# A change to a kernel

A Trainium2 kernel in raw Bass for eight cores. Each change is traced through the code before it is run; then its result is given, and at the end why.

## The inputs

From the reference program:

~~~python
D_MODEL = 1024
BATCH = 1
SEQ = 512
DEPTH = 1
MEM_LEN = 256
MLA_HEADS = 8
MLA_NOPE_DIM = 64
MLA_ROPE_DIM = 32
MLA_V_DIM = 64
MLA_Q_LORA = 384
MLA_KV_LORA = 256
FOX_HEADS = 8
FOX_HEAD_DIM = 64
MEM_HEADS = 4
MEM_HEAD_DIM = 128
N_BRANCHES = 3
D_FF = 2816
BLOCK_Q = 128
ROPE_THETA = 10000.0
LN_EPS = 1e-5
RMS_EPS = 1e-6
DEEPNORM_ALPHA = (2.0 * DEPTH) ** 0.25
DEEPNORM_BETA = (8.0 * DEPTH) ** -0.25
MLA_W = MLA_HEADS * MLA_V_DIM
FOX_W = FOX_HEADS * FOX_HEAD_DIM
MEM_W = MEM_HEADS * MEM_HEAD_DIM
IN_COLS = MLA_Q_LORA + MLA_KV_LORA + MLA_ROPE_DIM + 3 * FOX_W + FOX_HEADS + MEM_W + N_BRANCHES * D_MODEL
kernel_name = "hybrid_mla_fox_memxattn_macaron_deepnorm"
_drawn_inputs = setup_inputs
def setup_inputs(seed: int = 0) -> dict:
    key = jax.random.key(seed)
    ks = jax.random.split(key, 32)
    L = DEPTH
    def nrm(k, shape, scale):
        return jax.random.normal(k, shape, jnp.float32) * scale
    x = nrm(ks[0], (BATCH, SEQ, D_MODEL), 1.0)
    mem = nrm(ks[1], (BATCH, MEM_LEN, D_MODEL), 1.0)
    start = jax.random.randint(ks[2], (BATCH, 1), 0, 1024, dtype=jnp.int32)
    positions = (start + jnp.arange(SEQ, dtype=jnp.int32)[None, :]).astype(jnp.int32)
    return {
        "x": x,
        "mem": mem,
        "positions": positions,
        "ln1_g": 1.0 + nrm(ks[3], (L, D_MODEL), 0.02),
        "ln1_b": nrm(ks[4], (L, D_MODEL), 0.02),
        "ffn1_w_in": nrm(ks[5], (L, D_MODEL, 2 * D_FF), D_MODEL ** -0.5),
        "ffn1_w_down": nrm(ks[6], (L, D_FF, D_MODEL), D_FF ** -0.5 * DEEPNORM_BETA),
        "w_in": nrm(ks[7], (L, D_MODEL, IN_COLS), D_MODEL ** -0.5),
        "b_gate": nrm(ks[8], (L, N_BRANCHES * D_MODEL), 0.01),
        "mla_q_norm": 1.0 + nrm(ks[9], (L, MLA_Q_LORA), 0.02),
        "mla_w_uq": nrm(ks[10], (L, MLA_Q_LORA, MLA_HEADS * (MLA_NOPE_DIM + MLA_ROPE_DIM)), MLA_Q_LORA ** -0.5),
        "mla_kv_norm": 1.0 + nrm(ks[11], (L, MLA_KV_LORA), 0.02),
        "mla_w_ukv": nrm(ks[12], (L, MLA_KV_LORA, MLA_HEADS * (MLA_NOPE_DIM + MLA_V_DIM)), MLA_KV_LORA ** -0.5),
        "fox_b_f": 2.0 + nrm(ks[13], (L, FOX_HEADS), 0.5),
        "mem_w_kv": nrm(ks[14], (L, D_MODEL, 2 * MEM_W), D_MODEL ** -0.5),
        "w_br_mla": nrm(ks[15], (L, MLA_W, D_MODEL), MLA_W ** -0.5),
        "w_br_fox": nrm(ks[16], (L, FOX_W, D_MODEL), FOX_W ** -0.5),
        "w_br_mem": nrm(ks[17], (L, MEM_W, D_MODEL), MEM_W ** -0.5),
        "w_out": nrm(ks[18], (L, D_MODEL, D_MODEL), D_MODEL ** -0.5 * DEEPNORM_BETA),
        "ln2_g": 1.0 + nrm(ks[19], (L, D_MODEL), 0.02),
        "ln2_b": nrm(ks[20], (L, D_MODEL), 0.02),
        "ffn2_w_in": nrm(ks[21], (L, D_MODEL, 2 * D_FF), D_MODEL ** -0.5),
        "ffn2_w_down": nrm(ks[22], (L, D_FF, D_MODEL), D_FF ** -0.5 * DEEPNORM_BETA),
        "ln3_g": 1.0 + nrm(ks[23], (L, D_MODEL), 0.02),
        "ln3_b": nrm(ks[24], (L, D_MODEL), 0.02),
    }
def setup_inputs(seed=0):
    import zlib
    import numpy as np
    out = dict(_drawn_inputs(seed))
    spreads = {}
    factors = {'ln1_g': 2.942,
     'b_gate': 34.779,
     'mla_q_norm': 8.0,
     'mla_kv_norm': 8.0,
     'fox_b_f': 3.046,
     'ln2_g': 2.806,
     'ln2_b': 2.919,
     'ln3_g': 8.443,
     'ln3_b': 8.278}
    for name, (base, spread) in spreads.items():
        noise = np.random.default_rng([zlib.crc32(name.encode()), seed]).standard_normal(out[name].shape)
        drawn = base * np.exp(spread * noise) if base else spread * noise
        out[name] = __import__('jax').numpy.asarray(drawn.astype(out[name].dtype))
    for name, factor in factors.items():
        out[name] = (out[name] * factor).astype(out[name].dtype)
    return out
~~~

## The kernel

This version passes the check below. Parts that the changes do not touch are left out, as marked.

~~~python
from contextlib import ExitStack
import numpy as np
import concourse.bass as bass
from concourse import mybir
F32 = mybir.dt.float32
F32R = mybir.dt.float32r
I32 = mybir.dt.int32
ALU = mybir.AluOpType
ACT = mybir.ActivationFunctionType
AX = mybir.AxisListType
CORES = 8
P = 128
S, D, M = 512, 1024, 256
OWN = S // CORES
KD = D // P
NT = S // P
FF = 2816
NF = FF // P
HEADS, MEM_HEADS = 8, 4
NOPE, ROPE, DV = 64, 32, 64
QK_MLA = NOPE + ROPE
QL, KVL = 384, 256
KQ, KKV = QL // P, KVL // P
FOX_W = 512
ALPHA = 2.0 ** 0.25
LN_EPS, RMS_EPS = 1e-5, 1e-6
NEG = -1e30
NB = 512
CONSTS = 3 * P + OWN + 8
COLUMN_HALVES = [slice(0, NB // 2), slice(NB // 2, NB)]
LOW, HIGH = slice(0, OWN), slice(OWN, P)
C_CQ = 0
C_CKV = QL
C_KPE = QL + KVL
C_FQ = C_KPE + ROPE
C_FK = C_FQ + FOX_W
C_FV = C_FK + FOX_W
C_FLOG = C_FV + FOX_W
C_MQ = C_FLOG + HEADS
C_GATE = C_MQ + 512
UP2_HALF = FF // 2
UP2_CHUNKS = [min(NB, UP2_HALF - j) for j in range(0, UP2_HALF, NB)]
GATE_ORDER = (2, 0, 1)
RING = 4
PAIRS = [("mem", 0), ("mem", 1)] + [("mla", p) for p in range(4)] + [("fox", p) for p in range(4)]
STEPS = ["cq", "mq", "turn2", "g0_0", "mqF", "turn3", "g0_1", "fq", "ckv0", "cqF", "ckv1", "ssq", "fqF", "kf", "ssk", "L0", "uq", "L1",
         "g1_0", "T0", "uqF", "V0", "T1", "g1_1", "V1", "uK0", "uK1", "uK2", "uK3", "uV0", "uV1", "uV2", "uV3",
         "L2", "g2_0", "T2", "L3", "fk0", "V2", "T3", "L4", "g2_1", "V3", "T4", "L5", "fk1", "V4", "T5", "br0",
         "V5", "fk2", "fk3", "fv_0", "L6", "fv_1", "T6", "L7", "fv_2", "L8", "T7", "fv_3", "L9", "V6", "T8", "br1",
         "T9", "V7", "V8", "V9", "br2"]
PREPARE = {"turn3": "ckv1", "ckv0": "kf", "T0": "uK0", "uV3": "fk0", "L4": "fk1", "L5": "fk2", "T5": "fk3", "fk2": "fv_0", "fk3": "fv_1",
           "L6": "fv_2", "L7": "fv_3"}
STEP_BLOCKS = {"cq": 4, "mq": 4, "ckv0": 1, "ckv1": 1, "kf": 1, "fq": 4, "uq": KQ, "uK0": KKV}
STEP_BLOCKS |= {f"fk{j}": 1 for j in range(4)} | {f"fv_{j}": 1 for j in range(4)} | {f"br{i}": 4 for i in range(3)}
STEP_BLOCKS |= {f"g{i}_{h}": 4 for i in range(3) for h in range(2)}
BLOCK_ORDER = ([("up1", 2 * NF), ("dn1", NF), ("mk", 4), ("mv", 4)]
               + [(st, STEP_BLOCKS[st]) for st in STEPS if st in STEP_BLOCKS] + [("out", KD)]
               + [(f"{ab}{j}", KD) for j in range(len(UP2_CHUNKS)) for ab in "ab"] + [("dn2", NF)])
B, BLOCKS = {}, 0
for _name, _count in BLOCK_ORDER:
    B[_name] = BLOCKS
    BLOCKS += _count
COUNT = dict(BLOCK_ORDER)
def blocks_of(name):
    return range(B[name], B[name] + COUNT[name])
MEM_AFTER = 4
FROM, USED, USES = [], {}, {}
def use(name, blocks):
    USED[name], USES[name] = len(FROM), len(blocks)
    FROM.extend(blocks)
for _f in range(NF):
    use(f"up{_f}", [B["up1"] + 2 * _f, B["up1"] + 2 * _f + 1])
# ... lines 73 to 79 left out
def uses_of(name):
    return range(USED[name], USED[name] + USES[name])
def last_of(name):
    return USED[name] + USES[name] - 1
WIDTH = {}
# ... lines 85 to 87 left out
SPLIT = [n for name in USED for n in uses_of(name)
         if name in ("dn1", "uK0", "kf") or name[:3] in ("ckv", "fv_") or name[:2] in ("up", "mk", "mv", "fk")]
GROUPS = []
# ... lines 91 to 100 left out
BANK = {g: i % 4 for i, g in enumerate(GROUPS)}
BY_VECTOR = {g for g in GROUPS if g in ("cqF", "fv3") or g[:2] in ("uV", "br") or g[0] in "gb"}
def ordinals(names):
    return {g: i + 1 for i, g in enumerate(names)}
EMPTIED = (ordinals([g for g in GROUPS if g in BY_VECTOR])
           | ordinals([g for g in GROUPS if g not in BY_VECTOR and g not in ("out", "dn2")]))
NO_BLOCK = ordinals([g for g in GROUPS if g in ("cqF", "mqF", "ssq", "ssk", "fqF", "uqF")
                     or g[:2] == "uK" or g in ("uV0", "uV1", "uV2", "fv0", "fv1", "fv2")])
def shape_constants():
# ... lines 110 to 113 left out
    c[:, 2 * P + OWN:3 * P + OWN] = 0.5 * np.tile(np.eye(OWN), (2, 2))
# ... lines 115 to 125 left out
def causal_constants(core):
    token = (np.arange(S) + OWN * core) % S
    query = OWN * core + np.arange(P) % OWN
    mask = np.where(token[None, :] <= query[:, None], 0.0, NEG).astype(np.float32)
    seen = (token < OWN * (core + 1)).astype(np.float32)
    return mask, seen
def layer_program(nc, xT, x, memT, positions, weights, consts, mask_in, seen_in, ones_in, gate_bias, q_norm, kv_norm,
                  forget_bias, ln1_g, ln1_b, ln2_g, ln2_b, ln3_g, ln3_b, out):
    with ExitStack() as ctx:
        base = (nc.sbuf_base + 31) // 32 * 32
        limit = nc.sbuf_usable_end
        ctx.enter_context(nc.sbuf_tensor("arena", [P, (limit - base - 64) // 4], F32))
        def at(name, shape, dt, kb):
            size = 4
            for s in shape[1:]:
                size *= s
            offset = int(kb * 1024)
            assert base + offset + size <= limit, (name, base + offset + size, limit)
            return nc.alloc_sbuf_tensor_at(name, shape, dt, offset=base + offset)
        h = at("h", [P, NF, S], F32, 32)
        xstage = at("xstage", [P, KD, S], F32, 32)
# ... lines 147 to 151 left out
        xhi = at("xhi", [P, KD, S], F32R, 80)
        xlo = at("xlo", [P, KD, S], F32R, 96)
# ... lines 154 to 156 left out
        X = at("X", [P, NT, D], F32, 80)
# ... lines 158 to 220 left out
        x3 = at("x3", [P, NB], F32, 144)
        mT = at("merged_turned", [P, KD, OWN], F32, 148)
        x2T = at("x2_turned", [P, KD, OWN], F32, 150)
        hT = at("hidden_turned", [P, NF, OWN], F32, 32)
        ua = at("ua", [P, 2, NB], F32, 38)
        hid = at("hid", [P, 2, NB], F32, 42)
        raw_at = {f"s{i}": 183.75 + 4 * i for i in range(6)} | {f"r{i}": 16 + 4 * i for i in range(4)}
        raw_at |= {f"q{i}": 4 * ((i + 2) % 4) for i in range(4)} | {f"e{i}": 159 + 4 * i for i in range(6)}
        raw_at |= {f"x{i}": 48 + 4 * i for i in range(8)} | {f"a{i}": 84 + 4 * i for i in range(6)}
        raw_at |= {f"m{i}": 140 + 4 * i for i in range(2)} | {f"p{i}": 114 + 4 * i for i in range(2)}
        raw_at |= {f"k{i}": 40 + 4 * i for i in range(2)} | {"v0": 122, "u0": 128}
        RAW = {k: at(f"raw_{k}", [P, 1024], F32, o) for k, o in raw_at.items()}
        LO = {k: at(f"wlo_{k}", [P, 1024], F32R, o) for k, o in raw_at.items()}
        HI = [at(f"whi_{i}", [P, 1024], F32R, o) for i, o in enumerate((0, 4, 8, 12, 116, 120, 124))]
        K_FREE, V_FREE = USED["cq"] + 1, USED["cq"] + 15
        A_FIRST, K_LAST = USED["cq"] + 24, USED["g1_0"]
        E_FREE, A_FREE, X_FREE, P_FREE = USED["uK0"] + 24, USED["uK0"] + 34, USED["fv_3"] + 24, USED["a2"]
        def named(letter, count, first=0):
            return [f"{letter}{i}" for i in range(first, count)]
        def raw_places(n):
            places = named("s", 6) + named("r", 4)
            if n < USED["cq"] or n >= E_FREE:
                places += named("e", 6)
            elif n < USED["ckv0"]:
                places += named("e", 4)
            if K_FREE <= n < K_LAST:
# ... lines 247 to 261 left out
            if n >= A_FREE:
                places += named("a", 6)
            for j in range(4):
                if n >= X_FREE + 2 * j:
                    places += [f"x{j}", f"x{4 + j}"]
            if n >= X_FREE + 8:
                places += named("q", 4, 2)
            return places
        def oldest(choice, taken, since):
            last = {c: max([m for m, p in taken.items() if p == c and m >= since(c)], default=-1) for c in choice}
            best = min(choice, key=lambda c: last[c])
            return best, last[best]
        FIRST = 4
        again = {"e": E_FREE, "a": A_FREE}
        raw_place, raw_before, raw_lap = {}, {}, {}
        for n in range(len(FROM)):
            raw_place[n], raw_before[n] = oldest(raw_places(n), raw_place,
                                                 lambda c: again.get(c[0], 0) if n >= USED["uK0"] else 0)
            raw_lap[n] = sum(raw_place[m] == raw_place[n] for m in range(FIRST, n + 1))
        hi_place, hi_before = {}, {}
        for n in SPLIT:
            if n < FIRST - 1:
                hi_place[n], hi_before[n] = 4 + n, -1
            else:
                hi_place[n], hi_before[n] = oldest(range(4 if n < USED["cq"] else 2), hi_place, lambda c: 0)
        ps = ctx.enter_context(nc.psum_tensor("ps", [P, 8, NB], F32))
        def sem(name):
            return ctx.enter_context(nc.semaphore(name))
        w_raw = {c: sem(f"w_raw_{c}") for c in RAW}
        w_hi, w_lo_pool, w_lo_vec, w_used = sem("w_hi"), sem("w_lo_pool"), sem("w_lo_vec"), sem("w_used")
        x_in = [sem(f"x_in{k}") for k in range(KD)]
        xt_in = [sem(f"xt_in{t}") for t in range(NT)]
        c_in, k_in, mem_in = sem("c_in"), sem("k_in"), sem("mem_in")
        ln1_in, ln2_in, ln3_in = sem("ln1_in"), sem("ln2_in"), sem("ln3_in")
        tab_in, f_rows, y_out = sem("tab_in"), sem("f_rows"), sem("y_out")
        gb_in = [sem(f"gb_in{i}") for i in range(3)]
        x_hi, x_lo, zeroed = sem("x_hi"), sem("x_lo"), sem("zeroed")
        first_in = [sem(f"first_in{i}") for i in range(4 * FIRST)]
        first_hi, first_lo = sem("first_hi"), sem("first_lo")
        silu_done, h_done, hs_hi, hs_lo = sem("silu_done"), sem("h_done"), sem("hs_hi"), sem("hs_lo")
        mT_hi, mT_lo = sem("mT_hi"), sem("mT_lo")
        y_done, ln_v, ln_sd = sem("y_done"), sem("ln_v"), sem("ln_sd")
        t_done, t_hi, t_lo = sem("t_done"), sem("t_hi"), sem("t_lo")
        mem_ev = sem("mem_ev")
        grp_done, ev_act, ev_vec = sem("grp_done"), sem("ev_act"), sem("ev_vec")
        rms_v, cq_n = sem("rms_v"), sem("cq_n")
        ck_v, ck_n, ck_hi, ck_lo = sem("ck_v"), sem("ck_n"), sem("ck_hi"), sem("ck_lo")
        tab_v, tab_s, fg_s, fg_v, rot = (sem(n) for n in ("tab_v", "tab_s", "fg_s", "fg_v", "rot"))
        k_rope = sem("k_rope")
        s_done, masked, mx_done, ex_done = sem("s_done"), sem("masked"), sem("mx_done"), sem("ex_done")
# ... lines 312 to 319 left out
        low_by_pool = {n: n < USED["cq"] for n in SPLIT}
        lows = {n: sum(low_by_pool[m] == low_by_pool[n] for m in SPLIT[FIRST:] if m <= n) for n in SPLIT[FIRST:]}
        highs = ordinals(SPLIT[FIRST:])
        def wait_raw(eng, n):
            eng.wait_ge(w_raw[raw_place[n]], 16 * raw_lap[n])
        def wait_low(eng, n):
            eng.wait_ge(w_lo_pool if low_by_pool[n] else w_lo_vec, lows[n])
        def wait_group(eng, g):
            if g in NO_BLOCK:
                eng.wait_ge(grp_done, NO_BLOCK[g])
            else:
                name = {"uV3": "uK0", "fv3": "fv_3"}.get(g, g + "_1" if g[0] == "g" else g)
                eng.wait_ge(w_used, last_of(name) + 1)
        def wait_emptied(eng, g):
            if g == "out":
                eng.wait_ge(n2_v, 5)
            else:
                eng.wait_ge(ev_vec if g in BY_VECTOR else ev_act, EMPTIED[g])
        def raw_of(n):
            return RAW[raw_place[n]][:, 0:WIDTH.get(n, 1024)]
        def parts_of(n):
            return HI[hi_place[n]], LO[raw_place[n]]
        def pieces_after(k):
            first = {0: 0, 1: FIRST, 3: 2 * FIRST, 5: 3 * FIRST}
            return range(first[k], first[k] + FIRST) if k in first else ()
        def piece_columns(i):
            return slice(i // FIRST * 256, (i // FIRST + 1) * 256)
        def piece_of(place, i):
            return place[raw_place[i % FIRST]][:, piece_columns(i)]
        def turned(t):
            return ps[:, 2 * t:2 * t + 2, :].rearrange("p a (k m) -> p (a k) m", m=P)
        def pair_keys(kind):
            return M if kind == "mem" else S
        VALUES_BANK = {len(PAIRS) - 3: 5, len(PAIRS) - 1: 4}
        def values_bank(a):
            return VALUES_BANK.get(a, 7)
        blk = ctx.enter_context(nc.Block())
        @blk.sync
        def _(sp):
            def load(n):
                if n == K_FREE:
                    sp.wait_ge(hs_lo, 8)
                    sp.dma_start(lng[:], ln1_g.partition_broadcast(P)).then_inc(ln1_in, 16)
                    sp.dma_start(lnb[:], ln1_b.partition_broadcast(P)).then_inc(ln1_in, 16)
                elif n == V_FREE:
                    sp.wait_ge(w_used, last_of("dn1") + 1)
                elif n == A_FIRST:
                    sp.wait_ge(t_done, NT)
                elif n == E_FREE:
                    sp.wait_ge(pv_done, 2)
                    wait_emptied(sp, "uV3")
                    sp.wait_ge(rot, 8)
                    sp.wait_ge(f_rows, 16 * 4)
                    sp.wait_ge(k_rope, 16)
                elif n == A_FREE:
                    sp.wait_ge(pv_done, 6)
                elif n in range(X_FREE, X_FREE + 8, 2):
                    sp.wait_ge(w_used, USED["fv_0"] + (n - X_FREE) // 2 + 1)
                elif n == X_FREE + 8:
                    sp.wait_ge(w_used, last_of("fv_3") + 1)
                elif n == P_FREE:
                    sp.wait_ge(pv_done, len(PAIRS))
                if raw_before[n] >= 0:
                    sp.wait_ge(w_used, raw_before[n] + 1)
                sp.dma_start(raw_of(n), weights[FROM[n], :, 0:WIDTH.get(n, 1024)]).then_inc(w_raw[raw_place[n]], 16)
            xk = xT.rearrange("(k p) n -> k p n", p=P)
            for k in range(KD):
                sp.dma_start(xstage[:, k, :], xk[k]).then_inc(x_in[k], 16)
                for i in pieces_after(k) if k else ():
                    sp.dma_start(piece_of(RAW, i), weights[FROM[i % FIRST], :, piece_columns(i)]).then_inc(first_in[i], 16)
            for n in range(FIRST, 9):
                load(n)
            sp.dma_start(cst[:], consts).then_inc(c_in, 16)
            sp.dma_start(mask[:], mask_in).then_inc(k_in, 16)
            with nc.allow_non_contiguous_dma(reason="small per-feature parameters"):
                sp.dma_start(params[:, 0:KQ], q_norm.rearrange("(c p) -> p c", p=P)).then_inc(k_in, 16)
                sp.dma_start(params[:, KQ:KQ + KKV], kv_norm.rearrange("(c p) -> p c", p=P)).then_inc(k_in, 16)
                sp.dma_start(params[0:HEADS, 5:6], forget_bias.rearrange("(p a) -> p a", a=1)).then_inc(k_in, 16)
            sp.dma_start(seen[0:HEADS, :], seen_in.partition_broadcast(HEADS)).then_inc(tab_in, 16)
            for n in range(9, USED["up7"]):
                load(n)
                if n == 16:
                    sp.wait_ge(w_used, FIRST)
                    sp.dma_start(pos[NOPE:QK_MLA, :], positions.partition_broadcast(ROPE)).then_inc(tab_in, 16)
                if n == 13:
# ... lines 405 to 408 left out
            for t in range(NT):
                sp.dma_start(X[:, t, :], x[t * P:(t + 1) * P, :]).then_inc(xt_in[t], 16)
            for n in range(USED["dn1"] + 14, len(FROM)):
                load(n)
            sp.wait_ge(n3_v, 8)
# ... lines 414 to 416 left out
        def _(pool):
            nc.gpsimd.memset(zeros[:], 0.0).then_inc(zeroed, 1)
            for n in SPLIT[FIRST:]:
                if low_by_pool[n]:
                    pool.wait_ge(w_hi, highs[n])
                    nc.gpsimd.tensor_tensor(parts_of(n)[1][:], RAW[raw_place[n]][:], parts_of(n)[0][:].bitcast(F32),
                                            ALU.subtract).then_inc(w_lo_pool, 1)
            def by_halves(dst, src, s):
                for half, rows in enumerate((LOW, HIGH)):
                    pool.dma_start(dst[rows, :], src[half * NB:(half + 1) * NB].partition_broadcast(OWN)).then_inc(s, 16)
            pool.wait_ge(w_used, USED["dn1"])
            for i, br in enumerate(GATE_ORDER):
                if i == 2:
                    pool.wait_ge(w_used, last_of("dn1") + 1)
# ... lines 431 to 448 left out
        def _(act):
            upto = [FIRST]
            def high(n):
                wait_raw(act, n)
                if hi_before[n] >= 0:
                    act.wait_ge(w_used, hi_before[n] + 1)
                nc.scalar.activation(parts_of(n)[0][:], RAW[raw_place[n]][:], ACT.Copy).then_inc(w_hi, 1)
            def highs_through(n):
                while upto[0] < len(SPLIT) and SPLIT[upto[0]] <= n:
                    high(SPLIT[upto[0]])
                    upto[0] += 1
            def highs_after(n, stop=BLOCKS):
                while upto[0] < len(SPLIT) and SPLIT[upto[0]] < stop and hi_before[SPLIT[upto[0]]] <= n:
                    high(SPLIT[upto[0]])
                    upto[0] += 1
            def copy(dst, src, scale=None):
                if scale is None:
                    return nc.scalar.activation(dst, src, ACT.Copy)
                return nc.scalar.activation(dst, src, ACT.Copy, scale=scale)
            def load_table(func):
                nc.scalar.activation(unused, small[:, 2:3], func)
            R = slice(NOPE, QK_MLA)
            def hidden_part(f):
                act.wait_ge(h_done, f + 1)
                if f >= RING:
                    act.wait_ge(w_used, USED["dn1"] + f - RING + 1)
                copy(hhi[:, f % RING, :], h[:, f, :]).then_inc(hs_hi, 1)
            for i in range(FIRST):
                act.dma_start(piece_of(RAW, i), weights[FROM[i % FIRST], :, piece_columns(i)]).then_inc(first_in[i], 16)
            act.wait_ge(zeroed, 1)
            nc.scalar.activation(unused, zeros[:, 0:1], ACT.Silu)
            for k in range(KD):
                act.wait_ge(x_in[k], 16)
                copy(xhi[:, k, :], xstage[:, k, :]).then_inc(x_hi, 1)
                for i in pieces_after(k):
                    act.wait_ge(first_in[i], 16)
                    copy(HI[hi_place[i % FIRST]][:, piece_columns(i)], piece_of(RAW, i)).then_inc(first_hi, 1)
            highs_through(FIRST + 1)
            def mem_empty(dst, src, name):
                act.wait_ge(w_used, USED[name] + 1)
                copy(dst, src).then_inc(mem_ev, 1)
            for f in range(NF):
                na = USED[f"up{f}"]
                if f == NF - 1:
                    for g in range(RING):
                        hidden_part(g)
                act.wait_ge(w_used, na + 1)
                if f >= 2:
                    act.wait_ge(h_done, f - 1)
                nc.scalar.activation(silu[:, f % 2, :], ps[:, 2 * (f % 2), :], ACT.Silu).then_inc(silu_done, 1)
                highs_after(na + 1, USED["cq"])
                if f == MEM_AFTER - 1:
                    act.wait_ge(mem_in, 16)
                    copy(mThi[:], memstage[:]).then_inc(mT_hi, 1)
                elif MEM_AFTER < f <= MEM_AFTER + 4:
                    j = f - MEM_AFTER - 1
# ... lines 505 to 521 left out
            def deviation(q, src_sem, count, done):
                act.wait_ge(src_sem, count)
                nc.scalar.activation(rstd[0:q, 0:1], mvar[0:q, 1:2], ACT.Sqrt, bias=small[0:q, 2:3]).then_inc(done, 1)
            def turn_high(t):
                act.wait_ge(t_done, t + 1)
                if t == 0:
                    copy(xq[:], turned(0)[:, :, LOW])
                copy(x1hi[:, :, t * P:(t + 1) * P], turned(t)).then_inc(t_hi, 1)
            deviation(P, ln_v, 3, ln_sd)
            deviation(P, ln_v, 9, ln_sd)
# ... lines 532 to 534 left out
            def empty(g, dst, src, scale=None):
                wait_group(act, g)
                copy(dst, src, scale).then_inc(ev_act, 1)
            def gate_tanh(i):
                wait_emptied(act, f"g{i}")
                nc.scalar.activation(gates[:, i, :], gates[:, i, :], ACT.Tanh, scale=0.5).then_inc(gate_t, 1)
            for st in STEPS:
# ... lines 542 to 556 left out
                elif st == "kf":
                    wait_group(act, st)
                    act.wait_ge(k_in, 16 * 4)
                    nc.scalar.activation(kf[0:HEADS, :], ps[0:HEADS, bank, :], ACT.Identity,
                                         bias=params[0:HEADS, 5:6]).then_inc(fg_s, 1)
                    copy(kf[R, :], ps[R, bank, :]).then_inc(ev_act, 1)
                elif st == "ssq":
                    wait_group(act, st)
# ... lines 565 to 577 left out
                elif st[:2] == "fk":
                    j = int(st[2])
                    wait_group(act, st)
                    copy(Kfox[0:DV, 2 * j, :], ps[LOW, bank, :])
                    copy(Kfox[0:DV, 2 * j + 1, :], ps[HIGH, bank, :]).then_inc(ev_act, 1)
                    if j < 3:
                        gate_tanh(j)
                elif st == "uq":
                    empty(st, uq_sb[:], ps[:, bank, 0:HEADS * QK_MLA // 2])
                    act.wait_ge(ck_n, KKV)
                    copy(ckhi[:], craw[:]).then_inc(ck_hi, 1)
                elif st == "uqF":
                    empty(st, Qmla[0:QK_MLA, :, :].rearrange("p (b i) q -> p i b q", b=2),
                          ps[0:QK_MLA, bank, :].rearrange("p (i b q) -> p i b q", b=2, q=OWN), float(QK_MLA) ** -0.5)
                elif st[:2] == "uK":
                    p = int(st[2])
                    wait_group(act, st)
                    copy(Kmla[0:NOPE, 2 * p, :], ps[LOW, bank, :])
                    copy(Kmla[0:NOPE, 2 * p + 1, :], ps[HIGH, bank, :]).then_inc(ev_act, 1)
                elif st[:3] == "fv_":
                    if st == "fv_3":
                        for t in range(NT - 1):
                            empty(f"fv{t}", Vfox[:, t, :], ps[:, BANK[f"fv{t}"], :])
                elif st == "uV1":
                    act.wait_ge(t_done, NT)
                    copy(own[HIGH, :], X[LOW, 0, NB:D]).then_inc(own_moved, 1)
                elif st[0] == "L":
                    a = int(st[1:])
# ... lines 606 to 613 left out
                elif st[0] == "T":
# ... lines 615 to 618 left out
                    n = pair_keys(PAIRS[a][0])
                    copy(probT[:, a % 2, 0:n], ps[:, 6, 0:n]).then_inc(pt_ev, 1)
                elif st[0] == "V":
                    a = int(st[1:])
# ... lines 623 to 627 left out
                    else:
                        copy(oT[kind][:, p, :], ps[:, values_bank(a), 0:OWN]).then_inc(o_ev, 1)
                if st in PREPARE:
                    highs_through(last_of(PREPARE[st]))
            load_table(ACT.Sqrt)
            act.wait_ge(mt_done, 1)
            copy(mT[:, 0:4, :], ps[:, 4, 0:4 * OWN].rearrange("p (k q) -> p k q", q=OWN), 0.5).then_inc(mt_act, 1)
            def deviation_of_halves(v, done):
                act.wait_ge(v, 4)
                nc.scalar.activation(rstd[:, 0:1], var, ACT.Sqrt, bias=small[:, 2:3]).then_inc(done, 1)
            deviation_of_halves(n2_v, n2_sd)
            act.wait_ge(x2_done, 1)
            copy(x2T[:, 0:4, :], ps[:, 5, 0:4 * OWN].rearrange("p (k q) -> p k q", q=OWN)).then_inc(x2_act, 1)
            def hidden_turned(j):
                w = UP2_CHUNKS[j]
                act.wait_ge(ht_done, j + 1)
                copy(hT[:, 8 * j:8 * j + w // OWN, :],
                     ps[:, 4 + j % 2, 0:w].rearrange("p (f q) -> p f q", q=OWN)).then_inc(ht_ev, 1)
# ... lines 646 to 658 left out
        def _(dve):
            upto = [FIRST]
            def low(n):
                if not low_by_pool[n]:
                    dve.wait_ge(w_hi, highs[n])
                    nc.vector.tensor_tensor(parts_of(n)[1][:], RAW[raw_place[n]][:], parts_of(n)[0][:].bitcast(F32),
                                            ALU.subtract).then_inc(w_lo_vec, 1)
            def lows_through(n):
                while upto[0] < len(SPLIT) and SPLIT[upto[0]] <= n:
                    low(SPLIT[upto[0]])
                    upto[0] += 1
            def rest(dst, src, hi):
                return nc.vector.tensor_tensor(dst, src, hi.bitcast(F32), ALU.subtract)
            R = slice(NOPE, QK_MLA)
            def hidden_rest(f):
                dve.wait_ge(hs_hi, f + 1)
                rest(hlo[:, f % RING, :], h[:, f, :], hhi[:, f % RING, :]).then_inc(hs_lo, 1)
            def rotary_angles():
                dve.wait_ge(tab_in, 32)
# ... lines 678 to 684 left out
                magic = float(1.5 * 2 ** 23)
                nc.vector.tensor_scalar(angle[R, :], pos[R, :], small[R, 0:1], None, ALU.mult).then_inc(tab_v, 1)
                dve.wait_ge(tab_v, 1)
                nc.vector.tensor_scalar(turns[R, :], angle[R, :], 0.5 / np.pi, magic, ALU.mult, ALU.add).then_inc(tab_v, 1)
                dve.wait_ge(tab_v, 2)
                nc.vector.tensor_scalar(turns[R, :], turns[R, :], magic, None, ALU.subtract).then_inc(tab_v, 1)
                for n, c in enumerate(parts):
                    dve.wait_ge(tab_v, 3 + n)
                    nc.vector.scalar_tensor_tensor(angle[R, :], turns[R, :], -c, angle[R, :], ALU.mult,
                                                   ALU.add).then_inc(tab_v, 1)
                dve.wait_ge(tab_v, 7)
                nc.vector.tensor_scalar(angle[R, :], angle[R, :], 3.1415925, -3.1415925, ALU.min, ALU.max).then_inc(tab_v, 1)
            for k in range(KD):
                dve.wait_ge(x_hi, k + 1)
                rest(xlo[:, k, :], xstage[:, k, :], xhi[:, k, :]).then_inc(x_lo, 1)
                for i in pieces_after(k):
                    dve.wait_ge(first_hi, i + 1)
                    rest(piece_of(LO, i), piece_of(RAW, i),
                         HI[hi_place[i % FIRST]][:, piece_columns(i)]).then_inc(first_lo, 1)
            for f in range(NF):
                if f == MEM_AFTER:
                    dve.wait_ge(mT_hi, 1)
                    rest(mTlo[:], memstage[:], mThi[:]).then_inc(mT_lo, 1)
                if f == 10:
                    rotary_angles()
                if f == NF - 1:
                    for g in range(RING):
                        hidden_rest(g)
                dve.wait_ge(silu_done, f + 1)
                dve.wait_ge(w_used, USED[f"up{f}"] + 2)
                nc.vector.scalar_tensor_tensor(h[:, f, :], silu[:, f % 2, :], 0.5, ps[:, 2 * (f % 2) + 1, :],
# ... lines 716 to 718 left out
            def norm(t):
                r = res[:, t % 2, :]
                y = ps[:, 2 * t:2 * t + 2, :].rearrange("p a n -> p (a n)")
                if t < NT - 1:
                    dve.wait_ge(y_done, t + 1)
                else:
                    dve.wait_ge(w_used, last_of("dn1") + 1)
                dve.wait_ge(xt_in[t], 16)
# ... lines 727 to 740 left out
            def turn_low(t):
                dve.wait_ge(t_hi, t + 1)
                rest(x1lo[:, :, t * P:(t + 1) * P], turned(t), x1hi[:, :, t * P:(t + 1) * P]).then_inc(t_lo, 1)
            norm(0); norm(1); turn_low(0); turn_low(1)
            norm(2); norm(3); turn_low(2); turn_low(3)
            dve.wait_ge(k_in, 16 * 4)
            swap = [(k + ROPE // 2) % ROPE for k in range(ROPE)]
            def rotate(v, t, sin, cos, first):
                if first:
                    dve.wait_ge(rot, first)
                nc.vector.stream_shuffle(t, v, swap).then_inc(rot, 1)
                dve.wait_ge(rot, first + 1)
                nc.vector.tensor_tensor(t, t, sin, ALU.mult).then_inc(rot, 1)
                nc.vector.tensor_tensor(v, v, cos, ALU.mult).then_inc(rot, 1)
                dve.wait_ge(rot, first + 3)
                nc.vector.tensor_tensor(v, v, t, ALU.add).then_inc(rot, 1)
            H8 = slice(0, HEADS)
            for st in STEPS:
# ... lines 759 to 786 left out
                elif st == "g1_0":
                    dve.wait_ge(ck_hi, 1)
                    rest(cklo[:], craw[:], ckhi[:]).then_inc(ck_lo, 1)
                elif st == "V1":
                    dve.wait_ge(tab_s, 3)
# ... lines 792 to 824 left out
                elif st[:2] == "br":
# ... lines 826 to 833 left out
                    for part, cols in enumerate([slice(0, NB)] if i < 2 else COLUMN_HALVES):
                        nc.vector.scalar_tensor_tensor(dst[:, cols], gates[:, i, cols], 1.0, ps[:, bank, cols], ALU.add,
                                                       ALU.mult).then_inc(mg_v if i == 2 and part == 0 else ev_vec, 1)
                    if i == 1:
                        wait_emptied(dve, st)
# ... lines 839 to 888 left out
            nc.vector.scalar_tensor_tensor(res3_lo[:], x2[:], ALPHA, res3_hi[:].bitcast(F32), ALU.mult,
                                           ALU.subtract).then_inc(res3_v, 1)
            for j, w in enumerate(UP2_CHUNKS):
                if j >= 2:
                    dve.wait_ge(ht_done, j - 1)
# ... lines 894 to 899 left out
        def _(pe):
            mm = nc.tensor.matmul
            def weights_of(t, width):
                return t[:, 0:(1024 // width) * width].rearrange("p (k m) -> p k m", m=width)
            def passes(a, b):
                return ((a[0], b[0]), (a[0], b[1]), (a[1], b[0]))
            def feature_part(n, k, bank, xs, width=S):
                for i, (w, xp) in enumerate(passes(parts_of(n), xs)):
                    ins = mm(ps[:, bank, 0:width], weights_of(w, P)[:, k, :], xp[:, k, :],
                             start=k == 0 and i == 0, stop=k == KD - 1 and i == 2)
                return ins
            def feature_block(n, bank, xs, width=S):
                wait_low(pe, n)
                for k in range(KD):
                    ins = feature_part(n, k, bank, xs, width)
                ins.then_inc(w_used, 1)
            def own_columns(ns, lhs, width, bank, k0=0, chunks=None, fresh=True):
                for i, n in enumerate(ns):
                    wait_raw(pe, n)
                    k = k0 + i
                    for half, rows in enumerate((LOW, HIGH)):
                        ins = mm(ps[rows, bank, 0:width], lhs[:, k, :], raw_of(n)[:, half * width:(half + 1) * width],
                                 start=fresh and k == 0, stop=k == (chunks or len(ns)) - 1)
                    ins.then_inc(w_used, 1)
            def own_chunks(ns, lhs, width, bank):
                for i, n in enumerate(ns):
                    wait_raw(pe, n)
                    for half, rows in enumerate((LOW, HIGH)):
                        ins = mm(ps[rows, bank, 0:width], lhs[:, 2 * i + half, :],
                                 raw_of(n)[:, half * width:(half + 1) * width],
                                 start=i == 0, stop=i == len(ns) - 1)
                    ins.then_inc(w_used, 1)
            pe.wait_ge(zeroed, 1)
            for _ in range(5):
                mm(ps[:, 7, 0:M], zeros[:, 0:P], zeros[:], start=True, stop=True)
            for k in range(KD):
                pe.wait_ge(x_lo, k + 1)
                for n in range(FIRST):
                    if k % 2 == 0:
                        pe.wait_ge(first_lo, FIRST * (k // 2) + n + 1)
                    ins = feature_part(n, k, n, (xhi, xlo))
                    if k == KD - 1:
                        ins.then_inc(w_used, 1)
            def memory_keys(j):
                pe.wait_ge(mT_lo, 1)
                if j >= 2:
                    pe.wait_ge(mem_ev, j - 1)
                feature_block(USED[f"mk{j}"], 4 + j % 2, (mThi, mTlo), M)
            def memory_values(j):
                n = USED[f"mv{j}"]
                wait_low(pe, n)
                for k in range(2):
                    for kb in range(2):
                        for i, (mp, w) in enumerate(passes((mThi, mTlo), parts_of(n))):
                            ins = mm(ps[:, 6 + kb, :], mp[:, 2 * j + k, kb * P:(kb + 1) * P], weights_of(w, NB)[:, k, :],
                                     start=j == 0 and k == 0 and i == 0, stop=j == 3 and k == 1 and i == 2)
                ins.then_inc(w_used, 1)
            for f in range(FIRST // 2, NF):
                if f >= 2:
                    pe.wait_ge(h_done, f - 1)
                for ab in range(2):
                    feature_block(USED[f"up{f}"] + ab, 2 * (f % 2) + ab, (xhi, xlo))
                if MEM_AFTER <= f < MEM_AFTER + 4:
                    memory_keys(f - MEM_AFTER)
                elif MEM_AFTER + 4 <= f < MEM_AFTER + 8:
                    memory_values(f - MEM_AFTER - 4)
            def token_block(n, f, t, start, stop):
                for i, (hp, w) in enumerate(passes((hhi, hlo), parts_of(n))):
                    for half in range(2):
                        ins = mm(ps[:, 2 * t + half, :], hp[:, f % RING, t * P:(t + 1) * P],
                                 w[:, half * NB:(half + 1) * NB], start=start and i == 0, stop=stop and i == 2)
                return ins
            def turn_tile(t):
                pe.wait_ge(ln_v, 6 * (t + 1))
                for k in range(KD):
                    ins = nc.tensor.transpose(ps[:, 2 * t + k // 4, (k % 4) * P:(k % 4 + 1) * P],
                                              X[:, t, k * P:(k + 1) * P], ident)
                ins.then_inc(t_done, 1)
# ... lines 978 to 1001 left out
            def folds(src, size, count, bank):
                for i in range(count):
                    half = i % 2 if size is None else 0
                    if size is None:
                        o = ps[64 * half:64 * half + 64, bank, (i // 2) * OWN:(i // 2 + 1) * OWN]
                        cols = slice(64 * i, 64 * i + 64)
                    else:
                        o = ps[0:size, bank, i * OWN:(i + 1) * OWN]
                        cols = slice(size * i, size * i + size)
                    ins = mm(o, src[:, cols], stacked, start=True, stop=True)
                ins.then_inc(grp_done, 1)
            def free_bank(g):
                i = GROUPS.index(g)
                if i in (0, 2):
                    pe.wait_ge(t_lo, 1 + i // 2)
                if i >= 4:
                    wait_emptied(pe, GROUPS[i - 4])
            kinds = {"mem": (Qmem, mk), "mla": (Qmla, Kmla), "fox": (Qfox, Kfox)}
            rows_of = {"mem": P, "mla": QK_MLA, "fox": DV + 2}
            for st in STEPS:
# ... lines 1022 to 1132 left out
                elif st[0] == "V":
# ... lines 1134 to 1136 left out
                    if a in VALUES_BANK:
                        pe.wait_ge(ex_done, len(PAIRS))
                    else:
                        before = [b for b in range(a) if values_bank(b) == 7]
# ... lines 1141 to 1164 left out
                    ins.then_inc(pv_done, 1)
            pe.wait_ge(o_ev, len(PAIRS))
            pe.wait_ge(pt_ev, len(PAIRS))
            free_bank("out")
            pe.wait_ge(alpha_v, 2)
# ... lines 1170 to 1184 left out
            def average_moments(v, mean):
                pe.wait_ge(v, 2)
                mm(ps[:, 6, 0:2], halves_mean, mvar, start=True, stop=True)
                mm(ps[:, 6, 2:3], halves_off[:], mvar[:, 0:1], start=True, stop=True).then_inc(mean, 1)
            average_moments(n2_v, n2_mean)
            pe.wait_ge(o_ev, len(PAIRS))
            for half in range(2):
                pe.wait_ge(n2_v, 7 + half)
# ... lines 1193 to 1196 left out
            def turn_hidden(j):
                wait_emptied(pe, f"b{j}")
                if j >= 2:
                    pe.wait_ge(ht_ev, j - 1)
                for i in range(UP2_CHUNKS[j] // P):
                    cols = slice(i * P, (i + 1) * P)
                    ins = nc.tensor.transpose(ps[:, 4 + j % 2, cols], hid[:, j % 2, cols], ident)
                ins.then_inc(ht_done, 1)
# ... lines 1205 to 1224 left out
def weight_blocks(ffn1_w_in, ffn1_w_down, w_in, mla_w_uq, mla_w_ukv, mem_w_kv, w_br_mla, w_br_fox, w_br_mem,
                  w_out, ffn2_w_in, ffn2_w_down):
    blocks = np.zeros((BLOCKS, P, 1024), np.float32)
    def columns(n, w, c, width=P, chunks=KD, at=0):
        dst = blocks[n].reshape(P, chunks, 1024 // chunks)
        dst[:, :, at:at + width] = w[:, c:c + width].reshape(chunks, P, width).transpose(1, 0, 2)
    def row_chunks(name, w, c, width):
        per = 1024 // width
        for i, n in enumerate(blocks_of(name)):
            rows = w[i * per * P:(i + 1) * per * P, c:c + width]
            blocks[n, :, 0:per * width] = rows.reshape(per, P, width).transpose(1, 0, 2).reshape(P, per * width)
# ... lines 1236 to 1260 left out
    def turned_rows(w, half):
        return np.concatenate([w[h * half + c:h * half + c + P] for c in range(0, half, P) for h in range(2)])
# ... lines 1263 to 1265 left out
        for ab, first in (("a", 0), ("b", FF)):
# ... lines 1267 to 1272 left out
def build_program():
    nc = bass.Bass("TRN2", target_bir_lowering=False)
    def given(name, shape, dt=F32):
        return nc.dram_tensor(name, shape, dt, kind="ExternalInput").ap()
    layer_program(
        nc, given("xT", (D, S)), given("x", (S, D)), given("memT", (D, M)), given("positions", (S,), I32),
        given("weights", (BLOCKS, P, 1024)), given("consts", (P, CONSTS)), given("mask", (P, S)),
        given("seen", (S,)), given("ones", (HEADS, S)), given("gate_bias", (3 * D,)), given("q_norm", (QL,)),
        given("kv_norm", (KVL,)),
        given("forget_bias", (HEADS,)), *[given(f"ln{i}_{p}", (D,)) for i in (1, 2, 3) for p in "gb"],
        nc.dram_tensor("out", (OWN, D), F32, kind="ExternalOutput").ap())
    return nc
# ... lines 1285 to 1288 left out
    def one(a):
        return np.ascontiguousarray(np.asarray(a)[0])
# ... lines 1291 to 1302 left out
        first = OWN * core
# ... lines 1304 to 1310 left out
~~~

## The check

Each version is built for the chip and then run in the instruction-level simulator with its race detector on. The run must end, and the outputs must be finite and agree with the reference within bounds. A version can fail by a data race, a semaphore race, a deadlock, NaN or inf, wrong values, a read of memory that it has not written, or a refusal by the build. The simulator fills memory that was never written with NaN and refuses most reads of bytes that still belong to an earlier tile.

## Change 1, to the kernel above

~~~diff
--- before.py
+++ after.py
@@ -42,6 +42,8 @@
 UP2_CHUNKS = [min(NB, UP2_HALF - j) for j in range(0, UP2_HALF, NB)]
 GATE_ORDER = (2, 0, 1)
 RING = 4
+FIRST = 4
+CHUNKS = [(0, 1), (1, 2), (2, 4), (4, 6), (6, 8)]
 PAIRS = [("mem", 0), ("mem", 1)] + [("mla", p) for p in range(4)] + [("fox", p) for p in range(4)]
 STEPS = ["cq", "mq", "turn2", "g0_0", "mqF", "turn3", "g0_1", "fq", "ckv0", "cqF", "ckv1", "ssq", "fqF", "kf", "ssk", "L0", "uq", "L1",
          "g1_0", "T0", "uqF", "V0", "T1", "g1_1", "V1", "uK0", "uK1", "uK2", "uK3", "uV0", "uV1", "uV2", "uV3",
@@ -231,7 +233,10 @@
         raw_at |= {f"k{i}": 40 + 4 * i for i in range(2)} | {"v0": 122, "u0": 128}
         RAW = {k: at(f"raw_{k}", [P, 1024], F32, o) for k, o in raw_at.items()}
         LO = {k: at(f"wlo_{k}", [P, 1024], F32R, o) for k, o in raw_at.items()}
-        HI = [at(f"whi_{i}", [P, 1024], F32R, o) for i, o in enumerate((0, 4, 8, 12, 116, 120, 124))]
+        HI = [at(f"whi_{i}", [P, 1024], F32R, o) for i, o in enumerate((0, 4, 8, 12, 112, 116, 120, 124))]
+        RAW_FIRST = at("raw_first", [P, FIRST, 1024], F32, raw_at["s0"])
+        LO_FIRST = at("wlo_first", [P, FIRST, 1024], F32R, raw_at["s0"])
+        HI_FIRST = at("whi_first", [P, FIRST, 1024], F32R, 112)
         K_FREE, V_FREE = USED["cq"] + 1, USED["cq"] + 15
         A_FIRST, K_LAST = USED["cq"] + 24, USED["g1_0"]
         E_FREE, A_FREE, X_FREE, P_FREE = USED["uK0"] + 24, USED["uK0"] + 34, USED["fv_3"] + 24, USED["a2"]
@@ -271,7 +276,6 @@
             last = {c: max([m for m, p in taken.items() if p == c and m >= since(c)], default=-1) for c in choice}
             best = min(choice, key=lambda c: last[c])
             return best, last[best]
-        FIRST = 4
         again = {"e": E_FREE, "a": A_FREE}
         raw_place, raw_before, raw_lap = {}, {}, {}
         for n in range(len(FROM)):
@@ -280,7 +284,7 @@
             raw_lap[n] = sum(raw_place[m] == raw_place[n] for m in range(FIRST, n + 1))
         hi_place, hi_before = {}, {}
         for n in SPLIT:
-            if n < FIRST - 1:
+            if n < FIRST:
                 hi_place[n], hi_before[n] = 4 + n, -1
             else:
                 hi_place[n], hi_before[n] = oldest(range(4 if n < USED["cq"] else 2), hi_place, lambda c: 0)
@@ -289,14 +293,14 @@
             return ctx.enter_context(nc.semaphore(name))
         w_raw = {c: sem(f"w_raw_{c}") for c in RAW}
         w_hi, w_lo_pool, w_lo_vec, w_used = sem("w_hi"), sem("w_lo_pool"), sem("w_lo_vec"), sem("w_used")
-        x_in = [sem(f"x_in{k}") for k in range(KD)]
+        x_in = [sem(f"x_in{i}") for i in range(len(CHUNKS))]
         xt_in = [sem(f"xt_in{t}") for t in range(NT)]
         c_in, k_in, mem_in = sem("c_in"), sem("k_in"), sem("mem_in")
         ln1_in, ln2_in, ln3_in = sem("ln1_in"), sem("ln2_in"), sem("ln3_in")
         tab_in, f_rows, y_out = sem("tab_in"), sem("f_rows"), sem("y_out")
         gb_in = [sem(f"gb_in{i}") for i in range(3)]
         x_hi, x_lo, zeroed = sem("x_hi"), sem("x_lo"), sem("zeroed")
-        first_in = [sem(f"first_in{i}") for i in range(4 * FIRST)]
+        first_in = [sem(f"first_in{i}") for i in range(len(CHUNKS))]
         first_hi, first_lo = sem("first_hi"), sem("first_lo")
         silu_done, h_done, hs_hi, hs_lo = sem("silu_done"), sem("h_done"), sem("hs_hi"), sem("hs_lo")
         mT_hi, mT_lo = sem("mT_hi"), sem("mT_lo")
@@ -339,13 +343,10 @@
             return RAW[raw_place[n]][:, 0:WIDTH.get(n, 1024)]
         def parts_of(n):
             return HI[hi_place[n]], LO[raw_place[n]]
-        def pieces_after(k):
-            first = {0: 0, 1: FIRST, 3: 2 * FIRST, 5: 3 * FIRST}
-            return range(first[k], first[k] + FIRST) if k in first else ()
-        def piece_columns(i):
-            return slice(i // FIRST * 256, (i // FIRST + 1) * 256)
-        def piece_of(place, i):
-            return place[raw_place[i % FIRST]][:, piece_columns(i)]
+        def first_blocks(eng, i):
+            cols = slice(CHUNKS[i][0] * P, CHUNKS[i][1] * P)
+            eng.dma_start(RAW_FIRST[:, :, cols], weights[0:FIRST, :, cols].rearrange("n p c -> p n c")
+                          ).then_inc(first_in[i], 16)
         def turned(t):
             return ps[:, 2 * t:2 * t + 2, :].rearrange("p a (k m) -> p (a k) m", m=P)
         def pair_keys(kind):
@@ -382,11 +383,11 @@
                 if raw_before[n] >= 0:
                     sp.wait_ge(w_used, raw_before[n] + 1)
                 sp.dma_start(raw_of(n), weights[FROM[n], :, 0:WIDTH.get(n, 1024)]).then_inc(w_raw[raw_place[n]], 16)
-            xk = xT.rearrange("(k p) n -> k p n", p=P)
-            for k in range(KD):
-                sp.dma_start(xstage[:, k, :], xk[k]).then_inc(x_in[k], 16)
-                for i in pieces_after(k) if k else ():
-                    sp.dma_start(piece_of(RAW, i), weights[FROM[i % FIRST], :, piece_columns(i)]).then_inc(first_in[i], 16)
+            xk = xT.rearrange("(k p) n -> p k n", p=P)
+            for i, (k, k_end) in enumerate(CHUNKS):
+                sp.dma_start(xstage[:, k:k_end, :], xk[:, k:k_end, :]).then_inc(x_in[i], 16)
+                if i >= 2:
+                    first_blocks(sp, i)
             for n in range(FIRST, 9):
                 load(n)
             sp.dma_start(cst[:], consts).then_inc(c_in, 16)
@@ -473,16 +474,16 @@
                 if f >= RING:
                     act.wait_ge(w_used, USED["dn1"] + f - RING + 1)
                 copy(hhi[:, f % RING, :], h[:, f, :]).then_inc(hs_hi, 1)
-            for i in range(FIRST):
-                act.dma_start(piece_of(RAW, i), weights[FROM[i % FIRST], :, piece_columns(i)]).then_inc(first_in[i], 16)
+            for i in range(2):
+                first_blocks(act, i)
             act.wait_ge(zeroed, 1)
             nc.scalar.activation(unused, zeros[:, 0:1], ACT.Silu)
-            for k in range(KD):
-                act.wait_ge(x_in[k], 16)
-                copy(xhi[:, k, :], xstage[:, k, :]).then_inc(x_hi, 1)
-                for i in pieces_after(k):
-                    act.wait_ge(first_in[i], 16)
-                    copy(HI[hi_place[i % FIRST]][:, piece_columns(i)], piece_of(RAW, i)).then_inc(first_hi, 1)
+            for i, (k, k_end) in enumerate(CHUNKS):
+                cols = slice(k * P, k_end * P)
+                act.wait_ge(x_in[i], 16)
+                copy(xhi[:, k:k_end, :], xstage[:, k:k_end, :]).then_inc(x_hi, 1)
+                act.wait_ge(first_in[i], 16)
+                copy(HI_FIRST[:, :, cols], RAW_FIRST[:, :, cols]).then_inc(first_hi, 1)
             highs_through(FIRST + 1)
             def mem_empty(dst, src, name):
                 act.wait_ge(w_used, USED[name] + 1)
@@ -694,13 +695,12 @@
                                                    ALU.add).then_inc(tab_v, 1)
                 dve.wait_ge(tab_v, 7)
                 nc.vector.tensor_scalar(angle[R, :], angle[R, :], 3.1415925, -3.1415925, ALU.min, ALU.max).then_inc(tab_v, 1)
-            for k in range(KD):
-                dve.wait_ge(x_hi, k + 1)
-                rest(xlo[:, k, :], xstage[:, k, :], xhi[:, k, :]).then_inc(x_lo, 1)
-                for i in pieces_after(k):
-                    dve.wait_ge(first_hi, i + 1)
-                    rest(piece_of(LO, i), piece_of(RAW, i),
-                         HI[hi_place[i % FIRST]][:, piece_columns(i)]).then_inc(first_lo, 1)
+            for i, (k, k_end) in enumerate(CHUNKS):
+                cols = slice(k * P, k_end * P)
+                dve.wait_ge(x_hi, i + 1)
+                rest(xlo[:, k:k_end, :], xstage[:, k:k_end, :], xhi[:, k:k_end, :]).then_inc(x_lo, 1)
+                dve.wait_ge(first_hi, i + 1)
+                rest(LO_FIRST[:, :, cols], RAW_FIRST[:, :, cols], HI_FIRST[:, :, cols]).then_inc(first_lo, 1)
             for f in range(NF):
                 if f == MEM_AFTER:
                     dve.wait_ge(mT_hi, 1)
@@ -930,15 +930,15 @@
                                  start=i == 0, stop=i == len(ns) - 1)
                     ins.then_inc(w_used, 1)
             pe.wait_ge(zeroed, 1)
-            for _ in range(5):
+            for _ in range(6):
                 mm(ps[:, 7, 0:M], zeros[:, 0:P], zeros[:], start=True, stop=True)
-            for k in range(KD):
-                pe.wait_ge(x_lo, k + 1)
+            for i, (k, k_end) in enumerate(CHUNKS):
+                pe.wait_ge(x_lo, i + 1)
+                pe.wait_ge(first_lo, i + 1)
                 for n in range(FIRST):
-                    if k % 2 == 0:
-                        pe.wait_ge(first_lo, FIRST * (k // 2) + n + 1)
-                    ins = feature_part(n, k, n, (xhi, xlo))
-                    if k == KD - 1:
+                    for kk in range(k, k_end):
+                        ins = feature_part(n, kk, n, (xhi, xlo))
+                    if k_end == KD:
                         ins.then_inc(w_used, 1)
             def memory_keys(j):
                 pe.wait_ge(mT_lo, 1)
~~~

### Trace

1. The diff in order.
 - Globals: `FIRST = 4` and `CHUNKS` with five k ranges. The local `FIRST` goes.
 - `HI` gains an eighth place at 112 KiB. `RAW_FIRST`, `LO_FIRST` (at `raw_at["s0"]`) and `HI_FIRST` (at 112) alias these places.
 - `hi_place`: four fixed entries instead of three.
 - Semaphores: `x_in` 8 to 5, `first_in` 16 to 5.
 - Helpers: `first_blocks` replaces three piece functions.
 - SP: x and the first weights load by chunk. ACT: issues chunks 0 and 1 and makes high parts by chunk. DVE: low parts by chunk.
 - PE: six warm-up matmuls in bank 7, then chunked accumulation in banks 0 to 3.

2. Do the merged views coincide with the places that PE reads? PE still uses `parts_of(n)`, which is `HI[hi_place[n]], LO[raw_place[n]]`. For n = 0 `oldest` sees last = -1 everywhere and `min` takes the first entry, s0. For n = 1, 2, 3 it takes s1, s2, s3, since `named("s", 6)` leads the list. Their offsets are 183.75, 187.75, 191.75 and 195.75 KiB. `RAW_FIRST[:, n, :]` advances 1024*4 = 4096 bytes per n from 183.75, the same bytes. `HI` is now 0, 4, 8, 12, 112, 116, 120, 124 and `4 + n` gives 112 to 124. `HI_FIRST` has a 4 KiB pitch from 112. Both match for all four blocks.

3. Are the weights right? `weights[0:FIRST, :, cols]` replaces `weights[FROM[i % FIRST], ...]`. `up1` leads `BLOCK_ORDER`, so `B["up1"]` is 0; f = 0 gives blocks 0 and 1, f = 1 gives 2 and 3. Therefore `FROM[0:4]` is 0 to 3. The source "p n c" and the destination [128, 4, width] agree in shape, with partition first. Chunk 2 has columns 256:512, 1 KiB runs. `xk` is now "p k n", and `xk[:, 2:4, :]` is [128, 2, 512], matching `xstage[:, 2:4, :]`. No SBUF-side dim after the first steps partitions. Chunks cover k 0, 1, 2-3, 4-5, 6-7, columns 0 to 1024 without overlap.

4. Do the DMA semaphores count correctly? `x_in[i]` gets one increment of 16 and is awaited at 16. `first_in[0]` and `first_in[1]` are raised from ACT's queue, `first_in[2..4]` by SP under `if i >= 2`. Each has exactly one DMA, so no partial count from another transfer can meet a wait. ACT issues both of its loads before its first wait, so no cycle forms there.

5. ACT to DVE to PE by hand.
 - Chunk 0: ACT copies `xhi[:, 0:1, :]` (x_hi 1) and `HI_FIRST[:, :, 0:128]` (first_hi 1). DVE waits `x_hi` 1 and `first_hi` 1, then raises `x_lo` 1 and `first_lo` 1. PE waits both at 1.
 - Chunk 2: all values are 3, columns 256:512, k 2 and 3.
 - Chunk 4: all values are 5, columns 768:1024, k 6 and 7.
 `LO_FIRST` overwrites `RAW_FIRST` in place. ACT's read of those bytes is finished at `first_hi` i+1, and another chunk's DMA touches other columns. DVE reads and writes the same element positions with equal patterns. The subtraction is fp32 with all operands in SBUF, all starting at partition 0. `tensor_tensor` has no mode that splits one tensor over two ports, per the Trainium skill's page on VectorE perf modes, so in-place order is kept.

6. Does PSUM accumulation survive the new loop? For n = 0 in chunk 0, kk = 0 has `start` true at i = 0. Chunk 2 issues kk = 2, 3 with neither flag. Chunk 4 issues 6 then 7, with `stop` at k = 7, i = 2. Bank n belongs to n alone, so no other group's start clears it. `ins.then_inc(w_used, 1)` is under `k_end == KD`, after the inner loop, once each for n = 0 to 3. `w_used` reaches 4 as before. The Trainium skill's TensorE page says that matmuls complete in program order, so the last one speaks for its block. The sixth warm-up matmul writes zeros to bank 7 with start; `memory_values(0)` later starts afresh on that bank, and the same engine issues it.

7. What does the new high rotation alter? Now n = 4, 5, 6, 7 take places 0, 1, 2, 3 with `hi_before` -1; earlier n = 7 took place 0 after n = 3. n = 8 takes 0 after 4, n = 9 takes 1 after 5. `highs_through(5)` does 4 and 5. At f = 0, `highs_after(1)` now does 6 and also 7. Could ACT hang on raw 7? SP issues `range(FIRST, 9)` and raw 4 to 8 go to fresh places s4, s5, r0, r1, r2, with no `w_used` wait. At f = 2, `highs_after(5)` does 8 and 9, waiting `w_used` 5 and 6, which the two up2 blocks supply. PE for f = 4 needs them later. No wait points forward.

8. The transition at `cq`: the 74 split blocks before it occupy n = 0 to 73 (44 up, 8 memory, 22 dn1). n = 72 has place 0 and n = 73 has place 1, so the next takes 0 with before 72, the one after 1 with before 73. Both are met when dn1 ends, before PE reaches `ckv0`. A raw load to 8-16 KiB in the q places depends partly on left-out `raw_places`; `V_FREE` waits `last_of("dn1") + 1`, and the printed x/q branch comes much later.

9. Is 112 to 116 KiB free at the start? `xlo` is 8*512*4 = 16 KiB from 96, ending exactly at 112. `p0` starts at 114 but is used only from `P_FREE`, after all pairs. `v0` at 122 already overlapped the old entries at 120 and 124, and `u0` at 128 was already a neighbour of the one at 124. The other tensors are in left-out lines 147 to 151, 154 to 156 and 158 to 220, so a resident there cannot be excluded. A tenant written after `w_used` 1, such as an FFN scratch, would be ordered behind block 0's reads of 112-116.

10. Do other users keep old counts? Step 5 lowers the final `x_hi` and `x_lo` from 8 to 5, `first_hi` and `first_lo` from 16 to 5. Every printed wait on them is rewritten. Lines 405 to 408 are left out and could wait on one; nothing printed shows it. `h` aliases `xstage` at 32 KiB: DVE writes `h[:, 0, :]` after `silu_done` 1, which ACT raises after all its x copies and after `w_used` 1, itself behind DVE's last `x_lo`. That reuse stays ordered.

11. Weighing: places, counts, flags and rotation close. The riskiest access is the high-part write to the new bytes from 112 to 116 KiB. On its consumer side the PE line `pe.wait_ge(first_lo, i + 1)` closes it, on its neighbour the exact end of `xlo`; only an unseen tenant could break it. The forecast is a pass.

Verdict before the run: it passes the check (chance of passing: 80 in 100).

### Result

The version read memory that it had not written, or went out of bounds.

~~~text
RuntimeError: Attempt to read data for sbuf tensor whi_4_211 (id: 175) accessed memory that's potentially conflicting with
  - whi_first_217 (line 146, 
~~~

## Trying a fix

The message refuses a read through `whi_4_211` (id 175) because its bytes belong to `whi_first_217`; line 146 belongs to the latter's entry, where the message is cut. For n = 0, `hi_place` is 4, so `parts_of(0)` hands PE `HI[4]` at 112 KiB. ACT has just filled those bytes through the separate allocation `HI_FIRST`. Step 2 proved equal addresses, not equal tensors. The change's new `copy(HI_FIRST...)` set this off; its `rest(LO_FIRST...)` carries the same slip for s0 to s3, which PE would read through `LO`. All four first blocks need reads through the tensors that wrote them. `parts_of` supplies both the high and the low parts of the weights in `feature_part`, so one selection there mends both and keeps the merged transfers and copies.

~~~diff
--- before.py
+++ after.py
@@ -343,4 +343,6 @@
             return RAW[raw_place[n]][:, 0:WIDTH.get(n, 1024)]
         def parts_of(n):
+            if n < FIRST:
+                return HI_FIRST[:, n, :], LO_FIRST[:, n, :]
             return HI[hi_place[n]], LO[raw_place[n]]
         def first_blocks(eng, i):
~~~

PE now reads blocks 0 to 3 through the tensors that ACT and DVE wrote, at the same addresses, and no count changes. `weights_of` receives a [128, 1024] view and can slice it like a tensor. Later users of these places write and read through their own names. The remaining risks are an unseen tenant at 112 to 116 KiB and a left-out wait on an old count; both look smaller than the cured fault, so a pass is expected. Chance of passing: 84 in 100.

The patched version passed the check.

The pass confirms that reading blocks 0 to 3 through the tensors that wrote them satisfies the check. It does not prove the low-part half alone, and the patched version was not run on a chip. The patch only quiets the check: every byte, wait and instruction order stays. It gives up no overlap and no part of the change. The same selection could stand in `feature_part`.

## Why change 1 failed

The deciding rule is that the simulator refuses most reads of bytes that still belong to another tensor, this one among them. It comes from the stated check and the message, not from a skill page.

Before the change, ACT wrote `HI[hi_place[i % FIRST]]` and DVE wrote `piece_of(LO, i)`, the same tensors that PE took from `parts_of`. That shared name protected the first blocks.

By the printed offsets and the `first_lo` wait, a chip would read the intended bytes: only the checker objects.

The trace in hindsight. Step 2 closed with "Both match for all four blocks" on the strength of addresses alone. Its arithmetic is right, but the printed code showed separate `at(...)` calls for the writer's and the reader's tensors. Setting one name against the other would have shown the fault before the run.

Step 5 carried the error on: it followed ACT, DVE and PE through the semaphores without asking under which name PE reads. Step 11 is false where it says "only an unseen tenant could break it", since a printed alias did. The patched version passed with the bytes from 112 to 116 KiB still in use, so no unseen tenant there fails the check. The rotation in step 7 and the 74 blocks of step 8 recount correctly.

To carry over. When a change merges several buffers into one aliasing tensor so that one instruction can write them all, check that every reader of what it wrote goes through that tensor, until another tensor is written over those bytes; equal offsets do not satisfy this simulator, which follows ownership by tensor.
